# A change to a kernel

A Trainium2 kernel in Tile. Each change is traced through the code before it is run; then its result is given, and at the end why.

## The inputs

From the reference program:

~~~python
D_MODEL = 1024
BATCH = 1
SEQ = 1024
DEPTH = 1
MIX_WIDTH = D_MODEL
ATTN_WIDTH = MIX_WIDTH // 2
ATTN_HEADS = 8
ATTN_HEAD_DIM = ATTN_WIDTH // ATTN_HEADS
DILATED_PATTERNS = ((128, 1), (512, 4), (2048, 16))
ATTN_BLOCK = 128
ATTN_PAD_UNIT = ATTN_BLOCK * 16
HGRN_WIDTH = MIX_WIDTH - ATTN_WIDTH
HGRN_EXPAND = 128
HGRN_HEADS = HGRN_WIDTH // HGRN_EXPAND
HGRN_FDIM = HGRN_EXPAND
HGRN_IDIM = HGRN_WIDTH // HGRN_HEADS
HGRN_CHUNK = 64
D_FF = 2816
CONV_WIDTH = 3
NORM_EPS = 1e-6
IN_SIZES = (ATTN_WIDTH, ATTN_WIDTH, ATTN_WIDTH, HGRN_WIDTH, HGRN_WIDTH, HGRN_WIDTH, HGRN_WIDTH)
IN_TOTAL = sum(IN_SIZES)
IN_SPLITS = [sum(IN_SIZES[:j + 1]) for j in range(len(IN_SIZES) - 1)]
kernel_name = 'hybrid_dilated_attn_hgrn2_convglu'
_drawn_inputs = setup_inputs
def setup_inputs(seed: int = 0) -> dict:
    key = jax.random.key(seed)
    ks = jax.random.split(key, 13)
    f32 = jnp.float32
    nrm = lambda k, shape: jax.random.normal(k, shape, f32)
    return {
        'x': nrm(ks[0], (BATCH, SEQ, D_MODEL)),
        'norm1_g': 1.0 + 0.02 * nrm(ks[1], (DEPTH, D_MODEL)),
        'w_in': nrm(ks[2], (DEPTH, D_MODEL, IN_TOTAL)) * D_MODEL ** -0.5,
        'attn_norm_g': 1.0 + 0.02 * nrm(ks[3], (DEPTH, ATTN_WIDTH)),
        'hgrn_norm_g': 1.0 + 0.02 * nrm(ks[4], (DEPTH, HGRN_WIDTH)),
        'hgrn_lb_logits': 0.1 * nrm(ks[5], (DEPTH + 1, HGRN_WIDTH)),
        'w_out': nrm(ks[6], (DEPTH, MIX_WIDTH, D_MODEL)) * MIX_WIDTH ** -0.5,
        'norm2_g': 1.0 + 0.02 * nrm(ks[7], (DEPTH, D_MODEL)),
        'w_up': nrm(ks[8], (DEPTH, D_MODEL, 2 * D_FF)) * D_MODEL ** -0.5,
        'conv_w': nrm(ks[9], (DEPTH, CONV_WIDTH, D_FF)) * CONV_WIDTH ** -0.5,
        'conv_b': 0.02 * nrm(ks[10], (DEPTH, D_FF)),
        'w_down': nrm(ks[11], (DEPTH, D_FF, D_MODEL)) * D_FF ** -0.5,
        'final_norm_g': 1.0 + 0.02 * nrm(ks[12], (D_MODEL,)),
    }
def setup_inputs(seed=0):
    import zlib
    import numpy as np
    out = dict(_drawn_inputs(seed))
    spreads = {}
    factors = {'attn_norm_g': 4.947,
     'hgrn_norm_g': 8.0,
     'hgrn_lb_logits': 8.0,
     'norm2_g': 4.371,
     'conv_b': 6.374,
     'final_norm_g': 2.895}
    for name, (base, spread) in spreads.items():
        noise = np.random.default_rng([zlib.crc32(name.encode()), seed]).standard_normal(out[name].shape)
        drawn = base * np.exp(spread * noise) if base else spread * noise
        out[name] = __import__('jax').numpy.asarray(drawn.astype(out[name].dtype))
    for name, factor in factors.items():
        out[name] = (out[name] * factor).astype(out[name].dtype)
    return out
~~~

## The kernel

This version passes the check below. Parts that the changes do not touch are left out, as marked.

~~~python
import math
from contextlib import ExitStack
from itertools import islice
import concourse.bass as bass
import concourse.tile as tile
from concourse import mybir
from concourse._compat import with_exitstack
from concourse.masks import make_identity
F32 = mybir.dt.float32
F32R = mybir.dt.float32r
I32 = mybir.dt.int32
AF = mybir.ActivationFunctionType
ALU = mybir.AluOpType
PSUM = bass.MemoryType.PSUM
P = 128
SEQ = 1024
DM = 1024
NCT = DM // P
H2 = 512
NH = 8
DH = 64
NG = 4
NFF = 22
EPS = 1e-6
KS = 4
NPAIR = 10
BIG = 1e30
V_G1 = 0
V_AG = 8
V_HG = 12
V_LB = 16
V_G2 = 24
V_CW = 32
V_CB = V_CW + 3 * NFF
V_GF = V_CB + NFF
V_N = V_GF + 8
def f32(ap):
    return ap.bitcast(F32)
class Ring:
    def __init__(self, nc, pool, plan, tag="w", raws=5, depth=5, low=None):
        self.nc, self.pool, self.tag = nc, pool, tag
        self.RAWS, self.DEPTH, self.low = raws, depth, low or nc.gpsimd
        self.plan, self.at, self.live, self.n = list(plan), 0, {}, 0
        self.raws = 0
        self.aside = {}
        self.on_vector = ()
        self.order = self.pin = lambda ins: ins
        self.high = nc.scalar.copy
    def raw(self, src=None):
        t = self.pool.tile([P, H2], F32, tag=f"raw{self.tag}", name=f"raw{self.tag}{self.raws}", bufs=self.RAWS)
        self.raws += 1
        if src is not None:
            t = t[:, : src.shape[-1]]
            self.order(self.nc.sync.dma_start(t, src))
        return t
    def fill(self, count=99):
        while count and self.at < len(self.plan):
            key, src = self.plan[self.at]
            other = key in self.aside
            if (other and self.aside[key] is None) or (not other and self.n == self.DEPTH):
                return
            count -= 1
# ... lines 63 to 68 left out
            else:
                self.n += 1
                hi = self.pool.tile([P, H2], F32R, tag=f"{self.tag}hi", name=f"{self.tag}hi{i}", bufs=self.DEPTH)
                lo = self.pool.tile([P, H2], F32R, tag=f"{self.tag}lo", name=f"{self.tag}lo{i}", bufs=self.DEPTH)
            self.pin(self.high(hi[:, :w], raw))
            low = self.nc.vector if key in self.on_vector or key[0] in self.on_vector else self.low
            self.pin(low.tensor_sub(lo[:, :w], raw, f32(hi[:, :w])))
            self.live[key] = (hi, lo)
    def get(self, key):
        return self.live[key]
    def done(self, key):
        del self.live[key]
        self.n -= key not in self.aside
        self.fill()
class Mix:
    def __init__(self, nc, w):
        self.nc, self.w, self.g1 = nc, w, None
    def part(self, i):
        return self.w[:, H2 * i : H2 * (i + 1)]
    def a11(self, ring):
        self.g0, self.v0, self.v1 = (ring.raw(self.part(i)) for i in range(3))
        return self.g0
    def s1(self, ring):
        self.s = ring.raw()
        self.nc.vector.tensor_add(self.s, self.v0, self.v1)
        self.nc.vector.tensor_sub(self.v0, self.g0, self.v0)
        return self.s
    def s2(self, ring):
        self.nc.vector.tensor_sub(self.s, self.s, self.g0)
        return self.s
    def s3(self, ring):
        return self.v0
    def a12(self, ring):
        if self.g1 is None:
            self.g1 = ring.raw(self.part(3))
        return self.g1
    def s4(self, ring):
        self.nc.vector.tensor_sub(self.s, self.a12(ring), self.s)
        return self.s
    def a22(self, ring):
        return self.v1
class DownMix:
    def __init__(self, nc, pool, w, k, s, t, r, order):
        self.nc, self.pool, self.w, self.k, self.order = nc, pool, w, k, order
        self.s, self.t, self.r = s, t, r
    def load(self, f, i, t):
        self.order(self.nc.sync.dma_start(t, self.w[2 * self.k + f, :, i * H2 : (i + 1) * H2]))
        return t
    def a22(self, ring):
        self.s = self.load(1, 1, self.s)
        return self.s
    def s1(self, ring):
        self.load(0, 1, self.t)
        self.nc.vector.tensor_add(self.s, self.t, self.s)
        return self.s
    def a11(self, ring):
        self.load(0, 0, self.r)
        return self.r
    def s3(self, ring):
        self.nc.vector.tensor_sub(self.t, self.r, self.t)
        return self.t
    def s2(self, ring):
        self.nc.vector.tensor_sub(self.s, self.s, self.r)
        return self.s
    def a12(self, ring):
        self.load(1, 0, self.r)
        return self.r
    def s4(self, ring):
        self.nc.vector.tensor_sub(self.s, self.r, self.s)
        return self.s
class Fill:
    def __init__(self):
        self.q, self.credit = [], 0.0
    def add(self, *gens):
        self.q += gens
    def run(self, us=1e9):
        self.credit += us
        while self.q and self.credit > 0:
            c = next(self.q[0], None)
            if c is None:
                self.q.pop(0)
            else:
                self.credit -= c
        if us > 1e6:
            self.credit = 0.0
@with_exitstack
def hybrid_kernel(ctx: ExitStack, tc: tile.TileContext, xT, w_qk, w_tok, w_hg, w_out, w_up,
                  w_down, vecs, amask, hmask, out):
    nc = tc.nc
    PE, DVE, ACT, POOL = nc.tensor, nc.vector, nc.scalar, nc.gpsimd
    ctx.enter_context(tc.manual_schedule(engines={mybir.EngineType.PE}))
    def pool(name, side, **kw):
        return tc.tile_pool(name=name, bufs=1, side=side, reuse_waits="tile", **kw)
    cpool = ctx.enter_context(pool("const", "left"))
    ringp = ctx.enter_context(pool("ring", "left"))
    vec = cpool.tile([P, V_N], F32, name="vec")
    nc.scalar.dma_start(vec, vecs)
    ACT.preload_act_table_set("natural_log_exp_and_others")
    ones_r = cpool.tile([P, P], F32R, name="ones")
    ones = f32(ones_r)
    lb = cpool.tile([P, 96], F32, name="lb")
    epool = ctx.enter_context(pool("eps", "right"))
    eps_ = epool.tile([P, 120], F32, name="eps")
# ... lines 172 to 174 left out
    ident = rv.tile([P, P], F32, name="ident")
    R1T = rv.tile([P, P], F32, name="R1T")
# ... lines 177 to 182 left out
    def want(key, src):
        plan.append(((key, 0), src[:, 0:H2]))
        plan.append(((key, 1), src[:, H2 : 2 * H2]))
    def want_tok(key, g):
        for i in range(4):
            plan.append(((key, i), w_tok[g, i // 2, :, (i % 2) * H2 : (i % 2 + 1) * H2]))
    def want_iv(i):
        def piece(c):
            def load(ring):
                t = ring.raw()
                w = w_tok[2:4, c // 4, :, (c % 4) * 256 : (c % 4 + 1) * 256]
                ring.order(nc.sync.dma_start(t.rearrange("p (g n) -> p g n", g=2), w.rearrange("g p n -> p g n")))
                return t
            return load
        for c in range(NCT):
            plan.append(((("iv", i), c), piece(c)))
    def want_hg(kind, h):
        want((kind, h), w_hg[4 * {"hq": 0, "hf": 1, "hg": 2}[kind] + h])
    for i in range(2):
        for h in range(2):
            plan.append(((("qk", h), i), w_qk[h, :, i * H2 : (i + 1) * H2]))
    want_tok("V0", 0)
    for h in (2, 3):
# ... lines 206 to 216 left out
    HG = [(x, h, hf, hf == 1) for h in range(2) for x in ("hf", "hq", "hg") for hf in range(2)]
# ... lines 218 to 225 left out
    def out_order(hf, d):
        order = [(p, e) for p in range(2) for e in (d, d + 1)]
        return sorted(order, key=lambda x: x[1]) if (hf, d) == (0, 0) else order
    for hf in range(2):
        for d in range(0, NCT, 2):
            for part, e in out_order(hf, d):
                plan.append(((("out", hf, e), part), w_out[e, :, part * H2 : (part + 1) * H2]))
    def part(f, i):
        return w_up[f, :, H2 * i : H2 * (i + 1)]
# ... lines 235 to 241 left out
    ring = Ring(nc, ringp, plan)
    ring.on_vector = [("qk", 0), ("qk", 1), "V0"]
    def col(j):
        return vec[:, j : j + 1]
    def rstd(y, t, ss, inv):
        ACT.activation(t, ss, AF.Ln, bias=epst, scale=inv)
        ACT.activation(y, t, AF.Exp, scale=-0.5)
        ACT.activation(t, y, AF.Square)
        DVE.scalar_tensor_tensor(t, ss, EPS / inv, t, op0=ALU.add, op1=ALU.mult)
        ACT.activation(t, t, AF.Identity, bias=onehalf, scale=-0.5 * inv)
        DVE.tensor_mul(y, t, y)
        return y
    def rstd_part(y, t, ss, inv):
        ACT.activation(t, ss, AF.Ln, bias=epst, scale=inv)
        ACT.activation(y, t, AF.Exp, scale=-0.5)
        ACT.activation(t, y, AF.Square)
        DVE.scalar_tensor_tensor(t, ss, EPS / inv, t, op0=ALU.add, op1=ALU.mult)
        DVE.scalar_tensor_tensor(y, t, -3.0 / inv, y, op0=ALU.add, op1=ALU.mult)
        return y
    def parts_of(x, tile):
        hi, lo = tile("hi"), tile("lo")
        ACT.copy(hi, x)
        DVE.tensor_sub(lo, x, f32(hi))
        return hi, lo
    def sum_parts(ps, parts):
        for i, x in enumerate(parts):
            PE.matmul(ps, ones_r, x, start=(i == 0), stop=(i == len(parts) - 1))
    def rtile(name, dt=F32):
        return rv.tile([P, H2], dt, tag="r", name=name, bufs=8)
    def vtile(shape, dt, name):
        return rv.tile(shape, dt, tag="v", name=name, bufs=2)
    u_cm = pool("u", "left")
    up_ = u_cm.__enter__()
    uhi = up_.tile([P, NCT, SEQ], F32R, name="uhi")
    ulo = up_.tile([P, NCT, SEQ], F32R, name="ulo")
    R1 = up_.tile([P, SEQ], F32, name="R1")
    ps1_cm = pool("ps1", "left", space=PSUM)
    ps1 = ps1_cm.__enter__()
    def bank(tag, name):
        return ps1.tile([P, H2], F32, tag=tag, name=name, bufs=2)
    at_cm = pool("at", "right")
    at = at_cm.__enter__()
    drv_cm = tc.tile_pool(name="drv", bufs=1, space=bass.MemoryType.DRAM)
    drv = drv_cm.__enter__()
    def aside(i):
        t = at.tile([P, 2, H2], F32R, tag="k0", name=f"tw{i}", bufs=2)
        return t[:, 0], t[:, 1]
    ring.aside = {(("qk", 1), i): aside for i in range(2)}
    ring.aside["a12", 1] = None
    warm = bank("mm", "warm")
    def busy(n):
        for _ in range(n):
            PE.matmul(warm[:, :P], ones, ones, start=True, stop=True)
# ... lines 295 to 298 left out
    def load_x(hf, c):
        pin(nc.sync.dma_start(xts[hf][:, c], xT[c, :, halves[hf]]))
    sums = {}
    def scale_x(hf, c):
        t = halves[hf]
        x = xts[hf][:, c]
        pin(ACT.mul(uhi[:, c, t], x, col(V_G1 + c)))
        pin(DVE.scalar_tensor_tensor(ulo[:, c, t], x, col(V_G1 + c), f32(uhi[:, c, t]), op0=ALU.mult, op1=ALU.subtract))
    squares = {}
    def square_x(hf, c, order=lambda ins: ins):
        sq = squares[hf, c] = rtile(f"sq{hf}_{c}")
        order(ACT.activation(sq, xts[hf][:, c], AF.Square))
    def sum_x(hf, c, order=lambda ins: ins):
        if c == 1:
            sums[hf] = squares[hf, 0]
        order(DVE.tensor_add(sums[hf], sums[hf], squares[hf, c]))
    def rms1(hf):
        ss = bank("t", f"ss{hf}")
        PE.matmul(ss, ones, sums[hf], start=True, stop=True)
        st = bank("t", f"sst{hf}")
        for i in range(4):
            PE.matmul(st[:, i : i + 1], sums[hf][:, i * P : (i + 1) * P], ones[:, 0:1], start=True, stop=True)
        rstd(R1[:, halves[hf]], rtile(f"rt{hf}"), ss, 1.0 / DM)
        tm = rv.tile([P, 64], F32, name=f"rst{hf}")
        rstd(R1T[:, 4 * hf : 4 * hf + 4], tm[:, 0:4], st[:, 0:4], 1.0 / DM)
    ring.order = ring.pin = pin
    load_x(0, 0)
    ring.high = DVE.tensor_copy
    ring.fill(1)
    ring.high = ACT.copy
# ... lines 329 to 348 left out
    ring.order = ring.pin = lambda ins: ins
    def dense(key, hf, evac, last, tag="mm"):
        t = halves[hf]
        ps = bank(tag, f"p{key}{hf}".translate({ord(x): "_" for x in "(', )"}))
        for c in range(NCT):
            hi, lo = ring.get((key, c // 4))
# ... lines 355 to 360 left out
            busy(b[1])
            if last and c % 4 == 3:
                ring.done((key, c // 4))
            yield 0.65
        evac(ps)
    def tok(key, t, evac, last, tag="mm"):
        ps = bank(tag, f"p{key}_{t}")
        tk = slice(t * P, (t + 1) * P)
        for c in range(NCT):
            hi, lo = ring.get((key, c // 2))
            s = slice((c % 2) * 256, (c % 2 + 1) * 256)
            PE.matmul(ps[:, :256], uhi[:, c, tk], hi[:, s], start=(c == 0), stop=False)
            PE.matmul(ps[:, :256], uhi[:, c, tk], lo[:, s], start=False, stop=False)
            PE.matmul(ps[:, :256], ulo[:, c, tk], hi[:, s], start=False, stop=(c == NCT - 1))
            if last and c % 2 == 1:
                ring.done((key, c // 2))
            yield 0.33
        evac(t, ps)
    def two(kind, i, evac):
        key = f"{kind}_{i}"
        for e in range(2):
            o = bank("mm", f"p{key}_{e}")[:, :256]
            tk = slice((2 * i + e) * P, (2 * i + e + 1) * P)
            for c in range(NCT):
                hi, lo = ring.get((key, c // 2))
                s = slice((c % 2) * 256, (c % 2 + 1) * 256)
                PE.matmul(o, uhi[:, c, tk], hi[:, s], start=(c == 0), stop=False)
                PE.matmul(o, uhi[:, c, tk], lo[:, s], start=False, stop=False)
                PE.matmul(o, ulo[:, c, tk], hi[:, s], start=False, stop=(c == NCT - 1))
                if e and c % 2 == 1:
                    ring.done((key, c // 2))
                yield 0.33
            evac(2 * i + e, o)
    def tok_pair(i, evac, lag=2):
        ps = {}
        for k in range(NCT + lag):
            for e in range(2):
                c = k - e * lag
                if not 0 <= c < NCT:
                    continue
                if c == 0:
                    ps[e] = bank("mm", f"piv{i}_{e}")
                hi, lo = ring.get((("iv", i), c))
                tk = slice((2 * i + e) * P, (2 * i + e + 1) * P)
                PE.matmul(ps[e], uhi[:, c, tk], hi, start=(c == 0), stop=False)
                PE.matmul(ps[e], uhi[:, c, tk], lo, start=False, stop=False)
                PE.matmul(ps[e], ulo[:, c, tk], hi, start=False, stop=(c == NCT - 1))
                if e:
                    ring.done((("iv", i), c))
                yield 0.65
                if c == NCT - 1:
                    evac(2 * i + e, ps[e])
    fill = Fill()
    raw = {}
    iv = None
    if True:
        FAR, NEAR = 192, 256
        def by_residue(ap):
            return ap.rearrange("p (b l r) -> p b r l", l=32, r=4)
        def in_order(ap):
            return ap.rearrange("p (b r l) -> p b r l", l=32, r=4)
        nat = at.tile([P, SEQ], F32, tag="k0", name="nat", bufs=2)
        sel = at.tile([P, FAR + NEAR], F32, tag="P0", name="sel", bufs=2)
        mask = at.tile([P, FAR + NEAR], F32, name="mask")
        scratch = drv.tile([P, FAR + NEAR], F32, name="scratch")
        nat1 = at.tile([P, FAR + NEAR], F32, tag="P1", name="nat1", bufs=2)
        nc.sync.dma_start(nat1[:, 0:NEAR], amask[:, SEQ - NEAR :])
        nc.sync.dma_start(nat[0:32, 0:768], amask[0:P:4, 0:768])
        POOL.tensor_scalar(in_order(sel[:, FAR:]), by_residue(nat1[:, 0:NEAR]), DH ** 0.5, 0.0, op0=ALU.mult, op1=ALU.add)
        POOL.tensor_scalar(sel[0:32, 0:FAR], nat[0:32, 0:768:4], DH ** 0.5, 0.0, op0=ALU.mult, op1=ALU.add)
        nc.sync.dma_start(scratch[:, FAR:], sel[:, FAR:])
        nc.sync.dma_start(scratch[0:32, 0:FAR], sel[0:32, 0:FAR])
        for r in range(4):
            nc.sync.dma_start(mask[32 * r : 32 * r + 32, FAR:], scratch[r:P:4, FAR:])
            nc.sync.dma_start(mask[32 * r : 32 * r + 32, 0:FAR], scratch[0:32, 0:FAR])
        tri = [at.tile([P, 2, 2, P], F32, name=f"tri{i}") for i in range(2)]
        for t in tri:
            POOL.memset(t, 0.0)
        for v, n, inv in ((V_AG, 4, 1.0 / 512), (V_HG, 4, 1.0 / P), (V_G2, 8, 1.0 / DM), (V_GF, 8, 1.0 / DM)):
            pin(POOL.tensor_scalar(vec[:, v : v + n], vec[:, v : v + n], -0.5 * inv, 0.0, op0=ALU.mult, op1=ALU.add))
        qk = {}
        def qk_half(h, hf, last, tag="mm"):
            t = halves[hf]
            p, r0 = h // 2, 64 * (h % 2)
            def evac(ps):
                if p not in qk:
                    qk[p] = [at.tile([P, SEQ], F32, tag=x, name=f"{x}{p}", bufs=2) for x in ("qp", "kp")]
                qp, kp = qk[p]
                for dst, y in ((qp, slice(0, 64)), (kp, slice(64, 128))):
                    DVE.tensor_mul(in_order(dst[r0 : r0 + 64, t]), by_residue(ps[y]), by_residue(R1[y, t]))
            return dense(("qk", h), hf, evac, last, tag)
        def qk_block(h):
            return [qk_half(h, 0, False), qk_half(h, 1, True)]
        V = None
        vd = drv.tile([SEQ, NH * DH], F32, name="vd")
        def v_evac(g):
            def evac(t, ps):
                nonlocal V
                if V is None:
                    V = vtile([P, 8, NH, DH], F32, "V")
                x = at.tile([P, 256], F32, tag="vx", name=f"vx{g}_{t}", bufs=2)
                ACT.mul(x, ps[:, :256], R1T[:, t : t + 1])
                rows = vd[t * P : (t + 1) * P, 256 * g : 256 * g + 256]
                nc.scalar.dma_start(rows, x)
                dst = V[:, t, 4 * g : 4 * g + 4].rearrange("p h e -> p (h e)")
                for r in range(4):
                    nc.sync.dma_start(dst[32 * r : 32 * r + 32], rows.rearrange("(l r) e -> r l e", r=4)[r])
            return evac
        far_v = {}
        def load_far(p, kb):
            if kb == 0:
                far_v[p] = at.tile([P, 2, 4, P], F32, tag="vs", name=f"vs{p}", bufs=2)
            src = vd[H2 * kb : H2 * (kb + 1), P * p : P * (p + 1)]
            nc.sync.dma_start(far_v[p][:, kb], src.rearrange("(p r) e -> p r e", r=4))
        probs = {}
        def scores(p, b):
            qp, kp = qk[p]
            far = 32 * max(b - 1, 0)
            near = P if b == 0 else 2 * P
            k0 = (b + 1) * P - near
            n = far + near
            S = [bank("s", f"S{p}_{b}_{e}") for e in range(2)]
            rows = [slice(64 * e, 64 * e + 64) for e in range(2)]
            k4 = kp.rearrange("p (b r l) -> p r b l", r=4, l=32)
            for part in range(2 if far else 1):
                for r in range(4):
                    o = slice(32 * r, 32 * r + 32)
                    for e in range(2):
                        q = qp[rows[e], b * P + 32 * r : b * P + 32 * r + 32]
                        if part == 0:
                            PE.matmul(S[e][o, far:n], q, kp[rows[e], k0 : k0 + near], start=True, stop=True)
                        else:
                            PE.matmul(S[e][o, 0:far].rearrange("p (b l) -> p b l", l=32), q,
                                      k4[rows[e], r, 0 : b - 1], start=True, stop=True)
            m = mask[:, FAR - far :] if b else mask[:, FAR + P :]
            Ps = probs[p, b] = []
            for e in range(2):
                Pt = at.tile([P, FAR + NEAR], F32, tag=f"P{e}", name=f"P{p}_{b}_{e}", bufs=2)
                st = at.tile([P, 16], F32, tag="st", name=f"st{p}_{b}_{e}", bufs=8)
                DVE.tensor_tensor_reduce(Pt[:, :n], S[e][:, :n], m, -(DH ** -0.5), BIG * 3,
                                         op0=ALU.add, op1=ALU.min, accum_out=st[:, 0:1])
                ACT.activation(Pt[:, :n], Pt[:, :n], AF.Exp, bias=st[:, 0:1], scale=-1.0, accum_out=st[:, 2:3])
                DVE.reciprocal(st[:, 3:4], st[:, 2:3])
                POOL.tensor_scalar(Pt[:, :n], Pt[:, :n], st[:, 3:4], 1.0, op0=ALU.mult, op1=ALU.mult)
                Ps.append(Pt)
        near_t = {}
        far_t = None
        def turn(p, b):
            nonlocal far_t
            Ps = probs.pop((p, b))
            far = 32 * max(b - 1, 0)
            T = bank("t", f"Tn{p}_{b}").rearrange("p (e x q) -> p e x q", e=2, x=2)
            d = near_t[p, b] = at.tile([P, 2, 2, P], F32, tag="pl", name=f"pl{p}_{b}", bufs=5)
            x0 = 0 if b else 1
            for e in range(2):
                for x in range(x0, 2):
                    c = far + (x - x0) * P
                    PE.transpose(T[:, e, x], Ps[e][:, c : c + P], ident)
            ACT.copy(d[:, :, x0:], T[:, :, x0:])
            if not far:
                return
            T = bank("t", f"Tf{p}_{b}").rearrange("p (x e q) -> p x e q", e=2, x=2)
            parts = 1 + (far > P)
            for x in range(parts):
                for e in range(2):
                    PE.transpose(T[:, x, e], Ps[e][:, x * P : (x + 1) * P], ident)
            if b >= 4:
                if far_t is None:
                    far_t = at.tile([P, 2, 4, P], F32, tag="k0", name="far_t", bufs=2)
                    POOL.memset(far_t[96:P], 0.0)
                n = min(far, P)
                DVE.tensor_copy(far_t[0:n, :, b - 4], T[0:n, 0])
            if b % 4 >= 2:
                n = 32 * (b % 4 - 1)
                DVE.tensor_copy(tri[b // 4][0:n, :, b % 4 - 2], T[0:n, parts - 1])
        def values(p, hf):
            O = bank("o", f"O{p}_{hf}")
            v = far_v[p]
            O4 = O.rearrange("p (b q) -> p b q", b=4)
            rows = [slice(64 * e, 64 * e + 64) for e in range(2)]
            for i in range(4):
                b = 4 * hf + i
                t = near_t.pop((p, b))
                for x in (1, 0) if b else (1,):
                    for e in range(2):
                        PE.matmul(O4[rows[e], i], V[:, b - 1 + x, 2 * p + e], t[:, e, x], start=(i == 0 and x == 1), stop=False)
            for r in range(4):
                q = slice(32 * r, 32 * r + 32)
                if hf:
                    for e in range(2):
                        PE.matmul(O4[rows[e], :, q], v[:, 0, r, rows[e]], far_t[:, e, :, q], start=False, stop=False)
                for e in range(2):
                    PE.matmul(O4[rows[e], 2:, q], v[0:96, hf, r, rows[e]], tri[hf][0:96, e, :, q], start=False, stop=(r == 3))
            DVE.tensor_copy(raw[p, hf].rearrange("p (b l r) -> p b l r", l=32, r=4),
                            O.rearrange("p (b r l) -> p b l r", r=4, l=32))
        def iv_evac(t, ps):
            nonlocal iv
            if iv is None:
                iv = vtile([P, 8, 512], F32, "iv")
            ACT.mul(iv[:, t], ps, R1T[:, t : t + 1])
        all8 = range(8)
        v0 = [tok("V0", t, v_evac(0), t == 7, "mm" if t > 1 else "s") for t in all8]
        pairs = [[qk_half(h, hf, hf == 1, "o" if hf else "mm") for h in range(2)] for hf in range(2)]
        for h in (0, 0, 1, 1):
            next(pairs[0][h])
        for c in range(2, NCT):
            for g in pairs[0]:
                next(g)
        for c in range(NCT):
            for g in pairs[1]:
                next(g)
            if c == 2:
                rms1(0)
                for g in pairs[0]:
                    next(g, None)
                ring.fill()
        for c in range(NCT):
            square_x(1, c)
            if c:
                sum_x(1, c)
        fill.add(*v0[:3])
        fill.run()
        ring.on_vector = ["V1_0"] + [(x, h) for x in ("hf", "hq", "hg") for h in range(NG)]
        ring.on_vector += [(("out", 1, d), i) for d in range(NCT) for i in range(2)]
        scores(0, 0)
        fill.add(v0[3])
        fill.run()
        load_far(0, 0)
        rms1(1)
        for c in range(4):
            for hf in range(2):
                raw[c, hf] = rtile(f"raw_{c}_{hf}")
        fill.add(v0[4])
        fill.run()
        for g in pairs[1]:
            next(g, None)
        ivs = [tok_pair(i, iv_evac) for i in range(4)]
        twos = [two("V1", i, v_evac(1)) for i in range(4)]
        beside = [(v0[5:] + qk_block(2) + qk_block(3) + twos[:2], 39.3),
                  (qk_block(4) + qk_block(5) + twos[2:], 31.4),
                  (qk_block(6) + qk_block(7) + ivs[:1], 31.2),
                  (ivs[1:], 31.2)]
        ends = []
        for p in range(NH // 2):
            work, us = beside[p]
            fill.add(*work)
            for b in range(8):
                while ends:
                    values(*ends.pop())
                s = 8 * p + b + 1
                if s < 32:
                    scores(s // 8, s % 8)
                fill.run(us / 16)
                if b == 3:
                    load_far(p, 1)
                turn(p, b)
                if b == 6 and p < 3:
                    load_far(p + 1, 0)
                if b == 7:
                    fill.run()
                else:
                    fill.run(us / 16)
                if b % 4 == 3:
                    ends.append((p, b // 4))
        values(*ends.pop())
    drv_cm.__exit__(None, None, None)
    at_cm.__exit__(None, None, None)
    mix_cm = pool("mix", "right")
    mix = mix_cm.__enter__()
    attn_lo = mix.tile([P, 4, SEQ], F32R, name="attn_lo")
    rec_hi0 = mix.tile([P, 4, H2], F32R, name="rec_hi0")
    def gtile(name, dt=F32):
        return mix.tile([P, H2], dt, tag="g", name=name, bufs=4)
    attn_hi = vtile([P, 4, SEQ], F32R, "attn_hi")
    rec_hi = [rec_hi0, None]
    rec_lo = {}
    with pool("hg", "right") as hg:
        hm = hg.tile([P, P], I32, name="hm")
        nc.sync.dma_start(hm, hmask)
        def ht(tag, nm, bufs=1):
            return hg.tile([P, H2], F32, tag=tag, name=nm, bufs=bufs)
        def sigmoid(dst, src):
            ACT.activation(dst, src, AF.Exp, scale=-1.0)
            ACT.activation(dst, dst, AF.Ln, bias=1.0)
            ACT.activation(dst, dst, AF.Exp, scale=-1.0)
        gate = {}
        def f_half(h, hf, last):
            def evac(ps):
                nm = f"{h}_{hf}"
                A, B = ht("A", "A" + nm, 2), ht("B", "B" + nm, 2)
                DVE.tensor_mul(A, ps, R1[:, halves[hf]])
                DVE.tensor_scalar_max(A, A, -40.0)
                sigmoid(A, A)
                DVE.tensor_scalar(B, A, lb[:, 2 * NG + h : 2 * NG + h + 1], lb[:, NG + h : NG + h + 1],
                                  op0=ALU.mult, op1=ALU.add)
                ACT.activation(A, A, AF.Ln, bias=lb[:, h : h + 1], scale=lb[:, NG + h : NG + h + 1])
                gate[h, hf] = [A, B]
            return dense(("hf", h), hf, evac, last)
        def q_half(h, hf, last):
            def evac(ps):
                nm = f"{h}_{hf}"
                E, F = ht("E", "E" + nm, 2), ht("F", "F" + nm)
                DVE.tensor_mul(E, ps, R1[:, halves[hf]])
                DVE.tensor_scalar_max(F, E, -40.0)
                sigmoid(F, F)
                DVE.tensor_mul(E, E, F)
                gate[h, hf].append(E)
            return dense(("hq", h), hf, evac, last)
        G = {}
        def g_half(h, hf, last):
            def evac(ps):
                nm = f"{h}_{hf}"
                g_, F = gtile("G" + nm) if h < 2 else rtile("G" + nm), ht("F", "Fg" + nm)
                DVE.tensor_mul(g_, ps, R1[:, halves[hf]])
                DVE.tensor_scalar_max(F, g_, -40.0)
                sigmoid(F, F)
                POOL.tensor_mul(g_, g_, F)
                G[h, hf] = g_
            return dense(("hg", h), hf, evac, last)
        def attn_norm(hf):
            t = halves[hf]
            acc, s2 = gtile(f"asq{hf}"), gtile(f"asq{hf}_s")
            ACT.activation(acc, raw[0, hf], AF.Square)
            for c in range(1, 4):
                ACT.activation(s2, raw[c, hf], AF.Square)
                DVE.tensor_add(acc, acc, s2)
            parts = parts_of(acc, lambda x: (attn_hi if x == "hi" else attn_lo)[:, 0, t])
            yield
            ss = bank("t", f"ass{hf}")
            sum_parts(ss, parts)
            R = rstd_part(acc, s2, ss, 1.0 / 512)
            yield
            for c in range(4):
                if c == 2:
                    yield
                a = raw[c, hf]
                DVE.scalar_tensor_tensor(a, a, col(V_AG + c), R, op0=ALU.mult, op1=ALU.mult)
                ACT.copy(attn_hi[:, c, t], a)
                DVE.tensor_sub(attn_lo[:, c, t], a, f32(attn_hi[:, c, t]))
            yield
        lg = vec[:, V_LB : V_LB + 2 * NG]
        tm = hg.tile([P, NG], F32, name="lb_m")
        e01 = hg.tile([P, 2 * NG], F32, name="lb_e")
        DVE.tensor_tensor(tm, lg[:, 0:NG], lg[:, NG : 2 * NG], op=ALU.max)
        DVE.tensor_sub(e01[:, 0:NG], lg[:, 0:NG], tm)
        DVE.tensor_sub(e01[:, NG : 2 * NG], lg[:, NG : 2 * NG], tm)
        ACT.activation(e01, e01, AF.Exp)
        DVE.tensor_add(tm, e01[:, 0:NG], e01[:, NG : 2 * NG])
        DVE.reciprocal(tm, tm)
        DVE.tensor_mul(lb[:, 0:NG], e01[:, 0:NG], tm)
        DVE.tensor_scalar(lb[:, NG : 2 * NG], lb[:, 0:NG], -1.0, 1.0, op0=ALU.mult, op1=ALU.add)
        DVE.tensor_scalar(lb[:, 2 * NG : 3 * NG], lb[:, 0:NG], 1.0, -1.0, op0=ALU.mult, op1=ALU.add)
        AT = hg.tile([P, 4, P], F32, name="AT")
        POOL.memset(AT, 0.0)
        state = {}
        def recur(h, hf):
            A, B, E = gate.pop((h, hf))
            nm = f"{h}_{hf}"
            C = ht("C", "C" + nm)
            C3 = C.rearrange("p (c t) -> p c t", c=4)
            for c in range(4):
                s = slice(c * P, (c + 1) * P)
                DVE.tensor_tensor_scan(C[:, s], ones, A[:, s], 0.0, op0=ALU.mult, op1=ALU.add)
            sm = hg.tile([P, 12], F32, tag="sm", name=f"sm{nm}", bufs=2)
            DVE.tensor_copy(sm[:, 0:4], C3[:, :, 63])
            DVE.tensor_copy(sm[:, 4:8], C3[:, :, 127])
            DVE.tensor_sub(sm[:, 8:12], sm[:, 4:8], sm[:, 0:4])
            ex = hg.tile([P, 12], F32, tag="ex", name=f"ex{nm}", bufs=2)
            order = tc.keep_in_program_order if (h, hf) == (3, 1) else lambda ins: ins
            order(ACT.activation(ex, sm, AF.Exp))
            A3 = A.rearrange("p (c t) -> p c t", c=4)
            DVE.tensor_sub(A3, C3, sm[:, 0:4].unsqueeze(2).to_broadcast([P, 4, P]))
            order(ACT.activation(C, A, AF.Exp))
            order(ACT.activation(A, A, AF.Exp, scale=-1.0))
            DVE.tensor_mul(E, E, C)
            DVE.tensor_mul(B, B, A)
            yield
            psA = bank("s", f"psA{nm}")
            psK = bank("t", f"psK{nm}")
            for c in range(4):
                s = slice(c * P, (c + 1) * P)
# ... lines 742 to 750 left out
            yield
            psU = bank("s", f"psU{nm}")
            n = 3 if hf else 4
            for c in range(n):
                s = slice(c * P, (c + 1) * P)
                PE.matmul(psU[:, s], kT[:, s], iv[:, 4 * hf + c, h * P : (h + 1) * P], start=True, stop=True)
            U = ht("rs_m", f"U{nm}").rearrange("p (c t) -> p c t", c=4)
# ... lines 758 to 767 left out
            if hf == 0:
                state[h] = hg.tile([P, P], F32, tag="carry", name=f"carry{h}", bufs=2)
                POOL.tensor_copy(state[h], U[:, 3])
            yield
            psO = bank("o", f"psO{nm}")
            for c in range(4):
                s = slice(c * P, (c + 1) * P)
                no_state = hf == 0 and c == 0
                PE.matmul(psO[:, s], AT[:, c], iv[:, 4 * hf + c, h * P : (h + 1) * P], start=True, stop=no_state)
                if not no_state:
                    PE.matmul(psO[:, s], E[:, s], st[:, c], start=False, stop=True)
            sq, ss = ht("rs_m", f"hsq{nm}"), hg.tile([P, 12], F32, tag="sm", name=f"hss{nm}", bufs=2)
            for c in range(4):
                s = slice(c * P, (c + 1) * P)
                ACT.activation(sq[:, s], psO[:, s], AF.Square, accum_out=ss[:, c : c + 1])
            R = rstd_part(ss[:, 4:8], ss[:, 8:12], ss[:, 0:4], 1.0 / P)
            on = ht("rs_y", f"on{nm}")
            DVE.tensor_mul(on.rearrange("p (c v) -> p c v", c=4), psO.rearrange("p (c v) -> p c v", c=4),
                           R.unsqueeze(2).to_broadcast([P, 4, P]))
            yield
            psT = bank("t", f"psT{nm}")
            for c in range(4):
                s = slice(c * P, (c + 1) * P)
# ... lines 791 to 795 left out
        def split_rec(hf):
            if hf == 1:
                rec_hi[1] = vtile([P, 4, H2], F32R, "rec_hi1")
            for h in range(NG):
                g_ = G.pop((h, hf))
                rec_lo[h, hf] = (gtile if hf else rtile)(f"rl{h}_{hf}", F32R)
                ACT.copy(rec_hi[hf][:, h], g_)
                DVE.tensor_sub(rec_lo[h, hf], g_, f32(rec_hi[hf][:, h]))
        def weave(chain, us, n, other=None, skip=0):
            for i, _ in enumerate(chain):
                fill.run(us / n)
                if other and i >= skip:
                    next(other, None)
            fill.run()
        half = {"hf": f_half, "hq": q_half, "hg": g_half}
        fill.add(*[half[x](h, hf, last) for x, h, hf, last in HG])
        place = {x[:3]: i + 1 for i, x in enumerate(HG)}
        steps = []
        def rec_steps(h, hf):
            chain = iter(())
            def first():
                nonlocal chain
                chain = recur(h, hf)
                next(chain)
            yield first
            while True:
                yield lambda: next(chain, None)
        for n, (h, hf) in enumerate(((0, 0), (0, 1), (1, 0), (1, 1), (2, 0), (3, 0), (2, 1), (3, 1))):
# ... lines 824 to 830 left out
        done = 0
        fill.run(0.1)
        def play(end):
            nonlocal done
            while steps and steps[0][0] < end:
                at, f = steps.pop(0)
                fill.run(5.2 * (at - done))
                done = at
                f()
            fill.run(5.2 * (end - done))
            done = end
        play(len(HG))
        fill.run()
        u_cm.__exit__(None, None, None)
        hp_cm = pool("hres", "left")
        hp = hp_cm.__enter__()
        h_ = hp.tile([P, NCT, SEQ], F32, name="h")
        op_cm = pool("op", "left")
        op = op_cm.__enter__()
        def otile(tag, name, bufs, dt=F32):
            return op.tile([P, H2], dt, tag=tag, name=name, bufs=bufs)
        accs = {}
        def out_pair(hf, d0):
            t = halves[hf]
            ps, xr = {}, {}
            for part, d in out_order(hf, d0):
                key = ("out", hf, d)
                if part == 0:
                    xr[d] = otile("g", f"xr{hf}_{d}", 2)
                    nc.sync.dma_start(xr[d], xT[d, :, t])
                    ps[d] = bank({(1, 0): "s", (1, 2): "o", (1, 6): "s"}.get((hf, d0), "mm"), f"po{hf}_{d}")
                hi, lo = ring.get((key, part))
                for c in range(4):
# ... lines 864 to 866 left out
                    else:
                        mhi, mlo = rec_hi[hf][:, c], rec_lo[c, hf]
                    PE.matmul(ps[d], hi[:, s], mhi, start=(part == 0 and c == 0), stop=False)
                    PE.matmul(ps[d], hi[:, s], mlo, start=False, stop=False)
                    PE.matmul(ps[d], lo[:, s], mhi, start=False, stop=(part == 1 and c == 3))
                    if c == 3:
                        ring.done((key, part))
# ... lines 874 to 890 left out
        play(len(HG) + 8)
        fill.run()
        split_rec(1)
    u2_cm = [pool(f"u2{hf}", "left") for hf in range(2)]
    u2 = [None, None]
    def norm2(hf):
        t = halves[hf]
        ss = bank("t", f"ss2_{hf}")
        sum_parts(ss, accs[hf])
        yield
        if hf:
            y, tt = otile("cv", "r2y_1", 2), otile("w", "r2t_1", 1)
        else:
            y, tt = (n2p.tile([P, H2], F32, name=f"r2{x}_0") for x in "yt")
        R = rstd_part(y, tt, ss, 1.0 / DM)
        for c in range(NCT):
            if hf:
                uf = uf1[c] = atile(f"uf2_1_{c}")
            else:
                uf = n2p.tile([P, H2], F32, tag="uf", name=f"uf2_0_{c}", bufs=2)
# ... lines 911 to 915 left out
    def operand(hf, n, tag):
        hi = u2p[hf].tile([P, n, H2], F32R, tag=tag + "h", name=f"{tag}h{hf}")
        lo = u2p[hf].tile([P, n, H2], F32R, tag=tag + "l", name=f"{tag}l{hf}")
        return [(hi[:, c], lo[:, c]) for c in range(n)]
    u2p = [u2_cm[0].__enter__()]
    u2[0] = operand(0, NCT, "b1")
    fill.add(*[out_pair(1, d) for d in range(0, NCT, 2)])
    fill.run(6.0)
    with pool("n2", "left") as n2p:
        weave(norm2(0), 37.5, 2)
    mix_cm.__exit__(None, None, None)
    rv_cm.__exit__(None, None, None)
    u2p.append(u2_cm[1].__enter__())
    b12 = operand(1, KS, "b12")
    u2[1] = b12 + operand(1, NCT - KS, "b22")
    b11, b21, b22 = u2[0][0:KS], u2[0][KS : 2 * KS], u2[1][KS : 2 * KS]
    T = {x: operand(1, KS, f"T{x}") for x in (1, 2, 3)}
    OPS = ("B11", "B21", "B22", "T1", "T2", "T3", "T4")
    dram_cm = tc.tile_pool(name="acts", bufs=1, space=bass.MemoryType.DRAM)
    dram = dram_cm.__enter__()
    spill = {(x, k): dram.tile([P, H2], F32, name=f"sp{x}_{k}") for k in range(NPAIR) for x in OPS}
    spill |= {(f, hf): dram.tile([P, H2], F32, name=f"sp_{f}_{hf}") for f in range(2) for hf in range(2)}
# ... lines 938 to 940 left out
    def atile(name, dt=F32):
        return ff.tile([P, H2], dt, tag="a", name=name, bufs=10)
    ring.on_vector = ["s1", "s2", "s3", "s4"] + [(x, f) for x in ("a11", "a12", "a21", "a22") for f in range(2)]
    ring.aside["a12", 1] = lambda i: tuple(atile(f"{x}w{i}", F32R) for x in ("ahi", "alo"))
    ring.fill()
    def prod(ps, key, rhs, start, stop, last):
        hi, lo = ring.get(key)
        for n, (bhi, blo) in enumerate(rhs):
            s = slice(n * P, (n + 1) * P)
            PE.matmul(ps, hi[:, s], bhi, start=(start and n == 0), stop=False)
            PE.matmul(ps, hi[:, s], blo, start=False, stop=False)
            PE.matmul(ps, lo[:, s], bhi, start=False, stop=(stop and n == len(rhs) - 1))
        if last:
            ring.done(key)
    def plain(f, which, hf, last, ps):
        for i, x in enumerate(("a11", "a12") if which == "g" else ("a21", "a22")):
            prod(ps, (x, f), u2[hf][i * KS : (i + 1) * KS], i == 0, i == 1, last)
    gates, acts = {}, {}
    def out_dma(key, x, order=lambda ins: ins):
        order(nc.scalar.dma_start(spill[key], x))
# ... lines 961 to 964 left out
        def tap(j, dst, x):
            DVE.scalar_tensor_tensor(dst, x, col(V_CW + j * NFF + f), dst, op0=ALU.mult, op1=ALU.add)
# ... lines 967 to 976 left out
    def pair_sums(k, order=lambda ins: ins):
        fa, fb = 2 * k + 2, 2 * k + 3
        a11, a12, a21, a22 = (acts.pop(x) for x in ((fa, 0), (fa, 1), (fb, 0), (fb, 1)))
        for key, x in (("B11", a11), ("B21", a21), ("B22", a22)):
            out_dma((key, k), x, order)
        t1, t2, t4 = (atile(f"t{x}_{k}") for x in (1, 2, 4))
        for key, x, a, b in (("T1", t1, a12, a11), ("T2", t2, a22, t1), ("T3", a12, a22, a12), ("T4", t4, a21, t2)):
            order(DVE.tensor_sub(x, a, b))
            out_dma((key, k), x, order)
            yield
    def gate(f, hf, pg):
        g = otile("g", f"g{f}_{hf}", 2)
        ACT.copy(g, pg)
        return g
    def plain_conv(f, hf, g, pv):
        conv(f, hf, g, g, lambda: pv)
    def split(pair, x):
        ACT.copy(pair[0], x)
        DVE.tensor_sub(pair[1], x, f32(pair[0]))
    uf1 = {}
    def sum_123(c):
        x12, x22 = uf1[c], uf1[KS + c]
        t3 = otile("wq"[c % 2], f"t3_{c}", 1)
        DVE.tensor_sub(t3, x22, x12)
        for part in b11[c]:
            DVE.tensor_sub(x12, x12, f32(part))
        split(T[1][c], x12)
        split(T[3][c], t3)
        DVE.tensor_sub(x22, x22, x12)
        split(T[2][c], x22)
    def sum_4(c):
        x12, x22 = uf1[c], uf1[KS + c]
        hi, lo = b21[c]
        DVE.tensor_sub(x12, f32(hi), x22)
        DVE.tensor_add(x12, x12, f32(lo))
    n2 = norm2(1)
    p0 = {"g": bank("mm", "p0g"), "v": bank("mm", "p0v")}
    plain(0, "g", 0, False, p0["g"])
    next(n2)
    next(n2)
    plain(0, "v", 0, False, p0["v"])
    p1 = bank("s", "p1g0")
    plain(1, "g", 0, False, p1)
    tc.keep_in_program_order(ACT.preload_act_table_set("gelu_and_others"))
    for c in range(2):
        sum_123(c)
    plain_conv(0, 0, gate(0, 0, p0["g"]), p0["v"])
    q0 = {"g": bank("s", "p1g"), "v": bank("o", "p1v")}
    for which in "gv":
        plain(0, which, 1, True, q0[which])
    plain_conv(0, 1, gate(0, 1, q0["g"]), q0["v"])
    p1 = {("g", 0): p1, ("g", 1): bank("o", "p1g1")}
    plain(1, "g", 1, True, p1["g", 1])
    g1 = [gate(1, hf, p1["g", hf]) for hf in range(2)]
    for hf in range(2):
        sum_123(2 + hf)
        p1["v", hf] = bank("t", f"p1v{hf}")
        plain(1, "v", hf, hf == 1, p1["v", hf])
        plain_conv(1, hf, g1[hf], p1["v", hf])
    T[4] = operand(1, KS, "b12")
    def last_sums():
        for c in range(KS):
            sum_4(c)
            if c % 2:
                yield
        for c in range(KS):
            split(T[4][c], uf1[c])
        yield
    ps1_cm.__exit__(None, None, None)
    with pool("ps2", "left", space=PSUM) as ps2:
        def bank2(name):
            return ps2.tile([P, H2], F32, tag="u", name=name, bufs=8)
        def up(f, sums):
# ... lines 1050 to 1054 left out
            for i in (1, 2, 5, 6, 7, 3, 4) if f == 2 else (1, 5, 6, 7, 2, 3, 4):
# ... lines 1056 to 1066 left out
                elif i == 7:
                    DVE.tensor_add(w, ps[7], v)
                    DVE.tensor_add(u, ps[7], u)
                elif i == 2 and f > 2:
                    DVE.tensor_add(g0, ps[2], g0)
                elif i == 3:
                    DVE.tensor_add(v, ps[3], v)
            def end(order=lambda ins: ins):
                def val0():
                    order(DVE.tensor_add(u, ps[4], u))
                    return u
                conv(f, 0, g0, g0, val0, order)
                conv(f, 1, v, v, lambda: w, order)
# ... lines 1080 to 1093 left out
        X_ = dx.tile([P, 6, H2], F32, name="x")
        W01 = dx.tile([P, 8, H2], F32R, name="w01")
        STAGES = (("a22", "T4"), ("s1", "T1"), ("a11", "B11"), ("s3", "T3"), ("s2", "T2"), ("a12", "B21"),
                  ("s4", "B22"))
        r21, r11 = ([dw.tile([P, H2], F32, tag=x, name=f"{x}_{n}", bufs=NPAIR) for n in range(NPAIR)] for x in ("r21", "r11"))
        r22 = [dw.tile([P, H2], F32, tag="r22", name=f"r22_{n}", bufs=NPAIR) for n in range(NPAIR)]
# ... lines 1100 to 1102 left out
        for n, (key, _) in enumerate(first):
# ... lines 1104 to 1110 left out
        for key, _ in acts01[0] + acts01[1]:
            feed.aside[key] = lambda i: tuple(atile(f"{x}{i}", F32R) for x in ("ahi", "alo"))
        ring.low = DVE
        ring.order = feed.order = tc.keep_in_program_order
        for _ in range(4):
# ... lines 1116 to 1120 left out
        for _ in sums:
            pass
        X = [None] * KS
        late = []
        def h_at(i, j, d):
            return h_[:, KS * i + d, halves[j]]
        def add(i, j, d, x):
            DVE.tensor_add(h_at(i, j, d), x, h_at(i, j, d))
# ... lines 1129 to 1143 left out
        def final(k):
            t = pieces[k]
            w = t.stop - t.start
            ss = bank2(f"ssf{k}")
            if k == 2:
                for i in range(4):
                    PE.matmul(ss[:, :w], ones, facc[k][i], start=(i == 0), stop=(i == 3))
            else:
                sum_parts(ss[:, :w], facc[k])
            R, tt = (ttile(x, f"rf{x}_{k}", 2) for x in "yt")
            rstd_part(R[:, :w], tt[:, :w], ss[:, :w], 1.0 / DM)
            yield
            for d in range(NCT):
                DVE.scalar_tensor_tensor(h_[:, d, t], h_[:, d, t], col(V_GF + d), R[:, :w], op0=ALU.mult, op1=ALU.mult)
                if k == 2 and d >= 6:
                    (nc.sync if d % 2 else nc.scalar).dma_start(out[d, :, t], h_[:, d, t])
                elif d % 2:
                    q = nc.scalar if k == 2 and d == 3 else nc.sync
                    q.dma_start(out[d - 1 : d + 1, :, t].rearrange("d p t -> p d t"), h_[:, d - 1 : d + 1, t])
                yield
        def down_piece(k, tail):
# ... lines 1165 to 1167 left out
            for d in range(NCT):
                down_block(d, t, f"pdl{k}_{d}")
                i = d - 4 if d >= 6 and k == 2 else d % 2
                if facc[k][i] is None:
                    facc[k][i] = ttile(f"acc{i}", f"facc{k}_{i}", 2)[:, :w]
                    ACT.activation(facc[k][i], h_[:, d, t], AF.Square)
                else:
                    sq = ttile("sq", f"sqf{k}_{d}", 4)[:, :w]
                    ACT.activation(sq, h_[:, d, t], AF.Square)
                    (POOL if k == 2 and d % 2 == 0 else DVE).tensor_add(facc[k][i], facc[k][i], sq)
                if d >= 4:
                    next(tail, None)
# ... lines 1180 to 1184 left out
        for x, y in STAGES:
# ... lines 1186 to 1189 left out
                def ttile(tag, name, bufs, dt=F32):
                    return otile(tags[tag][0], name, tags[tag][1], dt)
# ... lines 1192 to 1194 left out
            for k in range(NPAIR):
# ... lines 1196 to 1203 left out
                feed.done((y, k))
                if last and k:
                    next(tail, None)
                for _ in range(-(-len(late) // (NPAIR - k))):
                    late.pop(0)()
            to = {"a22": ((1, 0),), "s1": ((0, 1), (1, 1)), "a11": ((0, 0),), "s3": ((1, 0), (1, 1)),
                  "s2": ((0, 1), (1, 0), (1, 1)), "a12": ((0, 0),), "s4": ((0, 1),)}[x]
            for d in range(KS):
# ... lines 1212 to 1215 left out
                elif x == "s2":
                    DVE.tensor_add(X[d], ps[d], X[d])
                    src = X[d]
                late += [lambda a=(i, j, d, src): add(*a) for i, j in to]
            if x in ("a12", "s4"):
                while late:
                    late.pop(0)()
        for cm in down_cm[:0:-1]:
            cm.__exit__(None, None, None)
        tp_cm = pool("tail", "left")
        tp = tp_cm.__enter__()
        def ttile(tag, name, bufs, dt=F32):
            return tp.tile([P, H2], dt, tag=tag, name=name, bufs=bufs)
# ... lines 1229 to 1231 left out
        for _ in final(2):
# ... lines 1233 to 1239 left out
_ARGS = ["xT", "w_qk", "w_tok", "w_hg", "w_out", "w_up", "w_down", "vecs", "amask", "hmask"]
# ... lines 1241 to 1246 left out
    def blocks(w, n):
        return c(w.reshape(8, P, n, P).transpose(2, 1, 0, 3)).reshape(n, P, 1024)
# ... lines 1249 to 1267 left out
def kernel(**inputs):
# ... lines 1269 to 1276 left out
    for name in _ARGS:
        v = lay[name]
        arrays[f"in_{name}_dram"] = v
        args.append(nc.dram_tensor(f"in_{name}_dram", v.shape, _mybir.dt.from_np(v.dtype), kind="ExternalInput").ap())
    args.append(nc.dram_tensor("out_0_dram", (8, P, SEQ), F32, kind="ExternalOutput").ap())
# ... lines 1282 to 1287 left out
~~~

## The check

Each version is built for the chip and then run in the instruction-level simulator with its race detector on. The run must end, and the outputs must be finite and agree with the reference within bounds. A version can fail by a data race, a semaphore race, a deadlock, NaN or inf, wrong values, a read of memory that it has not written, or a refusal by the build. The simulator fills memory that was never written with NaN and refuses most reads of bytes that still belong to an earlier tile. Tile gives a tile its slot at its first write; tiles of one tag take their slots in the order in which the code first writes them, while other ready work may be reordered; a deadlock over slots is found when the kernel is built. The race detector takes semaphore waits and drains, with what follows from them, as order. Queue order serves between TensorE's matmuls and transposes, except in the row-tile case below; on another engine it does not order a compute instruction's write after an earlier compute instruction's read, whatever the distance. It also counts as data races, when nothing orders them, two engines on one PSUM bank and 32-partition quadrant, reads included; two matmuls from different row tiles of one tiling mode into one bank and quadrant; and two Pool instructions in which different Q7 cores both read or both write the same 16 partitions, the cores being counted from each operand's start partition. A wait on an engine's compute instruction covers its earlier compute instructions. Most reads of SBUF or PSUM bytes last written under another tensor's name are refused, padding included.

## Change 1, to the kernel above

~~~diff
--- before.py
+++ after.py
@@ -479,7 +479,7 @@
             near = P if b == 0 else 2 * P
             k0 = (b + 1) * P - near
             n = far + near
-            S = [bank("s", f"S{p}_{b}_{e}") for e in range(2)]
+            S = [bank(("to" if b % 2 else "ss")[e], f"S{p}_{b}_{e}") for e in range(2)]
             rows = [slice(64 * e, 64 * e + 64) for e in range(2)]
             k4 = kp.rearrange("p (b r l) -> p r b l", r=4, l=32)
             for part in range(2 if far else 1):
@@ -594,6 +594,7 @@
         fill.run()
         for g in pairs[1]:
             next(g, None)
+        scores(0, 1)
         ivs = [tok_pair(i, iv_evac) for i in range(4)]
         twos = [two("V1", i, v_evac(1)) for i in range(4)]
         beside = [(v0[5:] + qk_block(2) + qk_block(3) + twos[:2], 39.3),
@@ -604,24 +605,26 @@
         for p in range(NH // 2):
             work, us = beside[p]
             fill.add(*work)
-            for b in range(8):
-                while ends:
-                    values(*ends.pop())
-                s = 8 * p + b + 1
-                if s < 32:
-                    scores(s // 8, s % 8)
-                fill.run(us / 16)
-                if b == 3:
+            for j in range(4):
+                if p or j:
+                    while ends:
+                        values(*ends.pop())
+                    for b in range(2):
+                        scores(p, 2 * j + b)
+                fill.run(us / 8)
+                if j == 2:
                     load_far(p, 1)
-                turn(p, b)
-                if b == 6 and p < 3:
-                    load_far(p + 1, 0)
-                if b == 7:
+                turn(p, 2 * j)
+                fill.run(us / 12)
+                turn(p, 2 * j + 1)
+                if j == 3:
                     fill.run()
+                    if p < 3:
+                        load_far(p + 1, 0)
                 else:
-                    fill.run(us / 16)
-                if b % 4 == 3:
-                    ends.append((p, b // 4))
+                    fill.run(us / 24)
+                if j % 2:
+                    ends.append((p, j // 2))
         values(*ends.pop())
     drv_cm.__exit__(None, None, None)
     at_cm.__exit__(None, None, None)
~~~

### Trace

1. The diff, in order.
 - `scores`: the S banks were both tag "s". Even b keeps "s","s"; odd b takes "t" for e=0 and "o" for e=1.
 - After `next(g, None)` over `pairs[1]`: a new `scores(0, 1)`.
 - The main loop: four steps j per p in place of eight steps b. Each calls `values` if due, then scores of 2j and 2j+1 (skipped at p=0, j=0), then turns 2j and 2j+1. `load_far(p, 1)` goes to j=2, `load_far(p+1, 0)` goes behind the last `fill.run()`, and the fill credits change. Tags touched: s, t, o, P0, P1, st, pl, vs, k0.

2. Does the loop produce each block once and before its use? At p=0, j=0 `if p or j` is false, and `probs` holds (0,0) and (0,1) from the two early calls. Then `turn(0,0)` and `turn(0,1)` pop them. At j=1 (0,2),(0,3) are made and popped. At p=1, j=0, (1,0) and (1,1) come next; the last are (3,6),(3,7). All 32 keys are made once and popped once.

3. Are the inputs of the early `scores(0, 1)` there? With b=1: far=0, near=256, k0=0, n=256. Queries are columns 128:256 and keys 0:256, all in half 0, written by the evacuations of `pairs[0]` after `rms1(0)`. The mask slice is `mask[:, 192:]`, 256 wide. The call needs nothing from half 1. Every input has its writer above it.

4. PSUM slots in the prologue. Tags mm, t, s and o have 2 slots each, 8 banks in all. Tag "o" holds the two accumulators of `pairs[1]`, opened at their first `next` and read by `evac` in the loop just above the new call. S0_1_1 is the third "o" tile, so it waits for the h=0 evacuation. That is a DVE multiply by R1, which depends on `rms1(1)`, and its matmuls are earlier in TensorE's program order. Tag "t" had ss1 and sst1, both read by the `rstd` calls of `rms1(1)`; S0_1_0 waits for such a reader. No awaited instruction needs a later matmul. Had the call stood before `rms1(1)`, it would have blocked; the diff puts it after that and after the evacuations.

5. PSUM slots in a middle trip: p=1, j=2, where TensorE keeps program order.
 - `values(1, 0)` takes an "o" slot. The other may still hold S1_3_1, whose only reader is DVE's `tensor_tensor_reduce`.
 - `scores(1, 4)` takes both "s" slots, last read for S1_2_0 and S1_2_1.
 - `scores(1, 5)` takes "t" and "o". The older "t" tiles are Tn and Tf of blocks 2 and 3, freed by copies; the older "o" tiles are S1_3_1 and O1_0.
 - `turn(1, 4)` takes two "t" tiles and `turn(1, 5)` two more. The second needs S1_5_0 reduced; that reduction waits for its own matmuls and for a P0 slot.
 Could that P0 slot depend on a later turn? See the next step.

6. Tags P0 and P1, 2 slots each. Order in P0: sel, P0_0_0, P0_1_0, P0_2_0 and so on. P0_0_0 and P0_1_0 need the other initial slot and sel's slot. Sel is last read by the DMA to `scratch`, whose result builds the mask, so no cycle forms. P0_2_0 needs P0_0_0 released by `turn(0, 0)`, and P0_3_0 needs `turn(0, 1)`. Both turns precede the scores of j=1 on TensorE. Exactly two blocks are live at once. P1 runs the same way behind nat1, and four "st" tiles per pair fit in 8 slots. The possible cycle of step 5 does not close.

7. "pl" with 5 slots: j=0 and j=1 make four near_t tiles, and `ends` gets (p,0) after j=1. The next step calls `values(p, 0)` first, popping four, before `turn` makes the fifth. At p+1, j=0, `values(p, 1)` pops blocks 4 to 7 before new turns. For p=3 the closing `values(*ends.pop())` does it. At most one entry is in `ends`.

8. tri and far_t. `values(p, 0)` reads tri[0] after blocks 2 and 3; `values(p, 1)` reads tri[1] and far_t after blocks 6 and 7 and before `turn(p+1, 4)`. First trip of far_t: the memset covers partitions 96:128, block 4 copies n=96 rows, block 5 copies 128. All four columns of both heads are written by block 7.

9. Can the moved far values arrive late or unwritten? `values(p, 0)` at the start of j=2 reads `v[0:96, 0]` only, loaded by `load_far(p, 0)`. `load_far(p, 1)` comes later in that step, ahead of `values(p, 1)`. For p=0 it reads vd rows 512:1024. Token block 4 is already done; blocks 5 to 7 lead `beside[0]`, about 7.9 us, against credit 39.3 × 0.625 = 24.6 us. For `load_far(2, 0)` group 1 tokens 0 to 3 come from `twos[:2]`, run in p=0; tokens 4 to 7 come from `twos[2:]` in p=1, before `load_far(2, 1)`. The vs slot for p+1 is that of p-1, whose `values(p-1, 1)` ran at p's start. All reads follow writes.

10. Fill credits: us/8 + us/12 + us/24 = us/4 per step, and j=3 drains the queue. `scores(p, 0)` for p≥1 now follows that drain, so qk[p] is complete. qk[p+1], in 2 slots, overwrites qk[p-1], whose last scores are in p-1. The loop's fill pieces use only "mm", and ring pieces are consumed in the old sequence. Parts of `dense` and `Ring.fill` are left out; the diff does not alter them.

11. Bank rules. S[0] is written from row tile 0:64 and S[1] from 64:128. Are they ever in one bank? The odd pair has different tags, the even pair two live tiles, so never. An "o" bank passes from the 64-row S matmuls to `values` matmuls of 128 rows only after DVE has read S, and that wait orders the two row tiles. The same holds for "t" and the transposes. The Trainium skill says two engines on one bank and quadrant collide, and banks are exclusive to one live tile here.

12. Written bits on reused banks. `values` starts with start=True on i=0, x=1 for each e, covering both quadrants of its 64 partitions. By the Trainium skill's PSUM page that clears the bits of the whole bank there, so later start=False columns overwrite S leftovers. In `scores` both parts use start=True, which clears bits and not data; columns 0:n are all written, and n is at most 448 of 512. `turn` copies only written parts. No stale score can enter a sum.

13. Space: no SBUF tile or PSUM tag was added. The arithmetic per block is unchanged, so values should stay as they were.

14. Weighing. No fault was found. The riskiest new access is the S tile in "o" and "t", above all S0_1_1 behind the `pairs[1]` accumulators; it is closed by `rms1(1)` and `next(g, None)` standing before `scores(0, 1)`. The 2-slot P tags close because both turns precede the next pair of scores. The forecast is a pass.

Verdict before the run: it passes the check (chance of passing: 90 in 100).

### Result

The version passed the check. It also gave the right result on a Trainium2 chip.

## Why change 1 passed

A near version deadlocked:

~~~text
DeadlockException: Deadlock detected!
Tile whi9_735 (needed by I-737, InstTensorCopy from kernel.py::73) is waiting for a slot of tag 'whi' of pool 'ring' (bufs=5); all of that tag's slots are held by whi4_336, whi5_342, whi6_348, whi7_357, whi8_387.
Tile raww14_920 (needed by I-921, InstDMACopy from kernel.py::54) is waiting for a slot of tag 'raww' of pool 'ring' (bufs=5); all of that tag's slots are held by raww10_745, raww11_757, raww12_769, raww13_902, raww9_733.
Tile S0_1_1_537 (needed by I-539, InstMatmult from kernel.py::491) is waiting for a slot of tag 'o' of pool 'ps1' (bufs=2); all of that tag's slots are held by p__qk___0_1_287, p__qk___1_1_291.
[cut]
~~~

From that version to this one:

~~~diff
--- before.py
+++ after.py
@@ -583,6 +583,5 @@
         ring.on_vector = ["V1_0"] + [(x, h) for x in ("hf", "hq", "hg") for h in range(NG)]
         ring.on_vector += [(("out", 1, d), i) for d in range(NCT) for i in range(2)]
-        for b in range(2):
-            scores(0, b)
+        scores(0, 0)
         fill.add(v0[3])
         fill.run()
@@ -596,4 +595,5 @@
         for g in pairs[1]:
             next(g, None)
+        scores(0, 1)
         ivs = [tok_pair(i, iv_evac) for i in range(4)]
         twos = [two("V1", i, v_evac(1)) for i in range(4)]
~~~

The weakest place is the first use of tag "o" by `scores(0, 1)`. That tag has `bufs=2`, and both slots hold the accumulators of `pairs[1]`, opened with tag `"o" if hf else "mm"`. They come free only when `evac` runs, in `for g in pairs[1]: next(g, None)`. The change puts `scores(0, 1)` directly after that loop, so S0_1_1 waits only for work already ahead of it.

In the near version both score blocks ran before `fill.add(v0[3])`, `rms1(1)` and that loop. TensorE is under `tc.manual_schedule`, so its program order stands. The message says `S0_1_1_537`, needed by an `InstMatmult`, waits for tag 'o', held by `p__qk___0_1_287` and `p__qk___1_1_291`. Their readers multiply by R1 of half 1, which needs the matmuls of `rms1(1)`, queued behind the stuck matmul: a cycle. The whi and raww lines are likely consequences, since the ring's slots are released by matmuls further down the queue.

The rule, from the message and the code: a tile's slot must be releasable without any instruction that stands behind its first writer on TensorE. In the loop each S tile in "t" or "o" awaits only readers of tiles whose matmuls came earlier.

The trace in hindsight. The forecast was right. Step 4 decided it: it found the "o" slots held by the `pairs[1]` accumulators, named R1 and `rms1(1)` as what frees them, and said an earlier call would have blocked, which the near version's message shows. Step 5 holds for tag "o": at p=1, j=2 the two latest "o" tiles before `values(1, 0)` are S1_1_1 and S1_3_1, so O1_0 follows S1_1_1, and when S1_5_1 comes the two before it are S1_3_1 and O1_0, as the step says; the matmuls of both stand ahead of it. The result settles the doubts on the P tags, "pl" and the written bits. Step 10 noted left-out parts of `dense` and `Ring.fill`, unaltered by the diff.

To carry over. When a tile is moved to a tag whose slots are held by open accumulators, check on an engine kept in program order that everything which frees those slots, including the matmuls its readers depend on, comes before the new tile's first write.
